# A change to a kernel

A Trainium2 kernel in raw Bass. Each change is traced through the code before it is run; then its result is given, and at the end why.

## The inputs

From the reference program:

~~~python
D_MODEL = 2048
BATCH = 1
SEQ = 512
DEPTH = 1
DEC_BATCH = 1
DEC_SEQ = 32
PAST_LEN = 128
CHUNK = 64
EPS = 1e-6
NEG = -1e30
GLA_HEADS = 4
GLA_DK = D_MODEL // 2 // GLA_HEADS
GLA_DV = D_MODEL // GLA_HEADS
GLA_GATE_RANK = 16
GLA_TAU = 16.0
SWA_HEADS = 16
SWA_KV_HEADS = 4
SWA_GROUP = SWA_HEADS // SWA_KV_HEADS
SWA_HEAD_DIM = 64
SWA_WINDOW = 128
SWA_BACK_CHUNKS = SWA_WINDOW // CHUNK
N_MEM = 256
MEM_HEADS = 4
MEM_HEAD_DIM = 256
REL_BUCKETS = 32
REL_MAX_DIST = 128
PEER_HEADS = 8
PEER_N_KEYS = 128
PEER_N_EXPERTS = PEER_N_KEYS * PEER_N_KEYS
PEER_QDIM = 256
PEER_TOPK = 16
PEER_BLOCK = 128
IN_SIZES = (GLA_HEADS * GLA_DK, GLA_HEADS * GLA_DK, GLA_HEADS * GLA_DV, GLA_HEADS * GLA_DV, GLA_GATE_RANK,
            SWA_HEADS * SWA_HEAD_DIM, SWA_KV_HEADS * SWA_HEAD_DIM, SWA_KV_HEADS * SWA_HEAD_DIM,
            MEM_HEADS * MEM_HEAD_DIM, 3 * D_MODEL)
IN_TOTAL = sum(IN_SIZES)
kernel_name = 'hybrid_stream_gla_swa_mem_peer'
~~~

The reference program's inputs, by name, type and shape:

~~~text
x_prompt: float32 [1, 512, 2048]
x_sample: float32 [1, 32, 2048]
mem_prompt: float32 [1, 256, 2048]
cache_mem_k: float32 [1, 1, 256, 4, 256]
cache_mem_v: float32 [1, 1, 256, 4, 256]
cache_swa_k: float32 [1, 1, 128, 4, 64]
cache_swa_v: float32 [1, 1, 128, 4, 64]
state_gla: float32 [1, 1, 4, 256, 512]
g_mix: float32 [1, 2048]
w_in: float32 [1, 2048, 14864]
w_gla_a2: float32 [1, 16, 1024]
b_gla_a: float32 [1, 1024]
g_gla_o: float32 [1, 512]
w_gla_o: float32 [1, 2048, 2048]
swa_sinks: float32 [1, 16]
w_swa_o: float32 [1, 1024, 2048]
g_mem: float32 [1, 2048]
w_mem_kv: float32 [1, 2048, 2048]
w_mem_o: float32 [1, 1024, 2048]
w_out: float32 [1, 2048, 2048]
rel_table: float32 [32, 16]
g_ffn: float32 [1, 2048]
w_peer_q: float32 [1, 2048, 2048]
g_peer_q: float32 [1, 256]
peer_keys: float32 [1, 8, 2, 128, 128]
peer_u: float32 [1, 16384, 2048]
peer_v: float32 [1, 16384, 2048]
g_final: float32 [2048]
~~~

## The kernel

This version passes the check below. Parts that the changes do not touch are left out, as marked.

~~~python
import math
from contextlib import ExitStack
import numpy as np
import concourse.bass as bass
from concourse import mybir
F32 = mybir.dt.float32
F32R = mybir.dt.float32r
U32 = mybir.dt.uint32
ALU = mybir.AluOpType
ACT = mybir.ActivationFunctionType
AX_X = mybir.AxisListType.X
P = 128
D_MODEL = 2048
KD = D_MODEL // P
SEQ, DEC_SEQ = 512, 32
T = SEQ + DEC_SEQ
HALF = T // 2
HALVES = ((0, HALF), (HALF, HALF))
N_MEM = 256
# ... lines 20 to 23 left out
GLA_HEADS, GLA_DK, GLA_DV, GLA_RANK, GLA_TAU = 4, 256, 512, 16, 16.0
SWA_HEADS, SWA_KV, SWA_GROUP, SWA_HD, SWA_WINDOW = 16, 4, 4, 64, 128
BAND = SWA_WINDOW + CHUNK
MEM_HEADS, MEM_HD = 4, 256
REL_BUCKETS, REL_MAX_DIST = 32, 128
PEER_HEADS, N_KEYS, PEER_HD, TOPK = 8, 128, 256, 16
PIECE_K = 8
PIECE = PIECE_K * P
RING = 4
# ... lines 33 to 37 left out
TD = 416
SPARSE = T - TD
SLOTS = PEER_HEADS * TOPK
VSET = 4
N_SETS = N_KEYS // VSET
SET_PIECES = VSET * KD // PIECE_K
# ... lines 44 to 47 left out
PIECES_UP = N_KEYS * 2
# ... lines 49 to 55 left out
AT_UP = AT_PQ + PIECES_SQUARE
AT_DOWN = AT_UP + PIECES_UP
# ... lines 58 to 80 left out
G_MIX, G_MEM, G_FFN, G_FINAL, G_GLA, G_PEER, G_ALL = 0, 16, 32, 48, 64, 68, 70
# ... lines 82 to 84 left out
        self.first = list(ahead)
# ... lines 86 to 119 left out
class Core:
    def __init__(self, nc, ctx, io):
        self.nc, self.io = nc, io
        self.ps = ctx.enter_context(nc.psum_tensor("ps", [P, 8, 512], F32))
# ... lines 124 to 127 left out
        self.gain = ctx.enter_context(nc.sbuf_tensor("gain_sb", [P, G_ALL], F32))
# ... lines 129 to 140 left out
        self.ones = self.const[:, C_ONES:C_ONES + P]
        self.eps = self.const[:, C_EPS:C_EPS + 1]
    def sem(self, name):
        return self.ctx.enter_context(self.nc.semaphore(name))
# ... lines 145 to 187 left out
    def use_piece(self, pe, slot, i, blocks, first_k=0, frees=True):
        pe.wait_ge(self.split_done, i + 1)
        held(pe)
        for kk, (accs, his, los, first, last, *more) in enumerate(blocks, first_k):
            before, done = more or (None, None)
            if before and needed(before[1]):
                pe.wait_ge(before[0], before[1])
                held(pe)
            at = self.halves_at(slot)
            hi = self.whi[:, at, kk * P:(kk + 1) * P]
            lo = self.wlo[:, at, kk * P:(kk + 1) * P]
            for acc, x in zip(accs, his):
                pe.matmul(acc, hi, x, start=first, stop=False)
            for acc, x in zip(accs, los):
                pe.matmul(acc, hi, x, start=False, stop=False)
            for acc, x in zip(accs, his):
                mm = pe.matmul(acc, lo, x, start=False, stop=last)
            if done:
                mm.then_inc(done, 1)
        if frees:
            mm.then_inc(self.piece_used, 1)
    def acc(self, buf, halves=HALVES):
        return [self.ps[:, 2 * buf + h, 0:n] for h, (_, n) in enumerate(halves)]
    def acc_view(self, buf, rows=P):
        return self.ps[0:rows, 2 * buf:2 * buf + 2, 0:HALF]
def halves_of(x):
    return x.rearrange("p (h t) -> p h t", h=2)
def parts(x, k, halves=HALVES):
    return [x[:, k, t0:t0 + n] for t0, n in halves]
class Norm:
    def __init__(self, core, ctx, name, x, n_chunks, n, gain_at, hi, lo, bank, x_ready, x_value=16):
        nc = core.nc
        sb = lambda s, shape: ctx.enter_context(nc.sbuf_tensor(f"{name}_{s}", shape, F32))
        self.core, self.x, self.n_chunks, self.n, self.gain_at = core, x, n_chunks, n, gain_at
        self.hi, self.lo = hi, lo
        self.sq, self.std, self.rstd = sb("sq", [P, 2, n]), sb("std", [P, n]), sb("rstd", [P, n])
# ... lines 224 to 226 left out
        self.sq_ready, self.sq_used = core.sem(f"{name}_sq_ready"), core.sem(f"{name}_sq_used")
        self.std_ready, self.rstd_ready = core.sem(f"{name}_std_ready"), core.sem(f"{name}_rstd_ready")
        self.scaled = core.sem(f"{name}_scaled")
# ... lines 230 to 232 left out
        self.sum = [core.ps[:, bank + j, 0:h] for j in range(2)]
        self.sum_view = core.ps[:, bank:bank + 2, 0:h]
        self.halves = ((0, h), (h, h))
# ... lines 236 to 240 left out
    def square(self, act, k):
        act.wait_ge(self.x_ready, self.x_value(k))
        if needed(k - 1):
            act.wait_ge(self.sq_used, k - 1)
        act.activation(self.sq[:, k % 2, :], self.x[:, k, :], ACT.Square).then_inc(self.sq_ready, 1)
    def root(self, act):
        act.wait_ge(self.sq_used, self.n_chunks)
        act.activation(self.std[:, :].rearrange("p (h t) -> p h t", h=2), self.sum_view, ACT.Sqrt,
                       bias=self.core.eps, scale=1.0 / (self.n_chunks * P)).then_inc(self.std_ready, 1)
# ... lines 250 to 256 left out
    def add_square(self, pe, k, slot, first, last):
        pe.wait_ge(self.sq_ready, k + 1)
        held(pe)
        for out, (t0, n) in zip(self.sum, self.halves):
            mm = pe.matmul(out, self.core.ones, self.sq[:, slot, t0:t0 + n], start=first, stop=last)
        mm.then_inc(self.sq_used, 1)
# ... lines 263 to 265 left out
    def invert(self, dve):
        dve.wait_ge(self.std_ready, 1)
        dve.reciprocal(self.rstd[:, :], self.std[:, :]).then_inc(self.rstd_ready, 1)
    def scale(self, dve, out=None):
        dve.wait_ge(self.rstd_ready, 1)
        g = lambda k: self.core.gain[:, self.gain_at + k:self.gain_at + k + 1]
        def rest(k):
            dve.wait_ge(self.hi_ready, k + 1)
            dve.tensor_tensor(self.lo[:, k, :], self.tmp[:, k % 2, :], self.hi[:, k, :].bitcast(F32),
                              ALU.subtract).then_inc(self.lo_ready, 1)
        for k in range(self.n_chunks):
            if self.four_ready and k % 4 == 0:
                dve.wait_ge(self.four_ready[k // 4], 16)
            if out is None:
                if needed(k - 1):
                    dve.wait_ge(self.lo_ready, k - 1)
            if out is not None:
                dve.scalar_tensor_tensor(out[:, k, :], self.x[:, k, :], g(k), self.rstd[:, :], ALU.mult,
                                         ALU.mult).then_inc(self.scaled, 1)
                continue
            dve.scalar_tensor_tensor(self.tmp[:, k % 2, :], self.x[:, k, :], g(k), self.rstd[:, :],
                                     ALU.mult, ALU.mult).then_inc(self.scaled, 1)
            if k:
                rest(k - 1)
        if out is None:
            rest(self.n_chunks - 1)
class Beside:
    def __init__(self, core, name, hi, lo, at, func, to, pieces=2):
        self.core, self.hi, self.lo, self.at, self.func, self.to = core, hi, lo, at, func, to
        self.pieces = pieces
        self.ready, self.stored = core.sem(f"{name}_ready"), core.sem(f"{name}_stored")
    def stage(self, ctx, name):
        self.out = ctx.enter_context(self.core.nc.sbuf_tensor(f"{name}_beside", [P, T], F32, side="right"))
    def piece(self, pe, n, phase, piece, lo_ready=None, acc=3, after=None):
        after = n if after is None else after
# ... lines 301 to 303 left out
        before = lambda k: (lo_ready[0], lo_ready[1] + k // lo_ready[2] + 1) if lo_ready else None
# ... lines 305 to 311 left out
        piece = k0 // PIECE_K
# ... lines 313 to 320 left out
        for piece in range(self.pieces):
# ... lines 322 to 332 left out
def stage_memory_kv(core, h_hi, h_lo, kv, kv_stored):
    nc, io = core.nc, core.io
    FOUR, SQUARES, X_SUM, X_SCALE, POOL_FIRST = 4, 3, 6, 7, RING
    with ExitStack() as ctx:
# ... lines 337 to 339 left out
        squares, std, rstd = sb("squares", [P, N_MEM]), sb("std", [P, N_MEM]), sb("rstd", [P, N_MEM])
# ... lines 341 to 343 left out
        tmp_ready, hi_ready, lo_ready, sq_ready = sem("tmp_ready"), sem("hi_ready"), sem("lo_ready"), sem("sq_ready")
        sq_added, sum_ready, std_ready, rstd_ready = sem("sq_added"), sem("sum_ready"), sem("std_ready"), sem("rstd_ready")
# ... lines 346 to 353 left out
        added = total = core.ps[:, 6, 0:N_MEM]
        sq = lambda k: x[:, k, :]
# ... lines 356 to 362 left out
        def _(sp):
            part = lambda n: slice(FOUR * n, FOUR * n + FOUR)
# ... lines 365 to 400 left out
        def _(act):
# ... lines 402 to 419 left out
            for b in range(MEM_BLOCKS):
                for piece in range(2):
# ... lines 422 to 428 left out
                    if piece == 0:
                        for k in x_squares_of(b):
                            square_x(k)
                        if b == X_SCALE:
                            act.wait_ge(sum_ready, 2)
                            act.activation(halves_of(x_std[:, :]), x_total, ACT.Sqrt, bias=core.eps,
                                           scale=1.0 / D_MODEL).then_inc(std_ready, 1)
# ... lines 436 to 440 left out
                if b == 0:
                    act.wait_ge(core.const_loaded, 16)
                    act.wait_ge(sum_ready, 1)
                    act.activation(std[:, :], total, ACT.Sqrt, bias=core.eps,
                                   scale=1.0 / D_MODEL).then_inc(std_ready, 1)
# ... lines 446 to 448 left out
        def _(dve):
# ... lines 450 to 460 left out
            def add(k, total, square, result, ready, done):
# ... lines 462 to 498 left out
class Winograd:
# ... lines 500 to 510 left out
        self.core, self.hi, self.lo, self.stage, self.at = core, hi, lo, stage, at
# ... lines 512 to 516 left out
        self.copied, self.added = sem("copied"), sem("added")
# ... lines 518 to 545 left out
        first, rest = slice(0, HALF), slice(HALF, T)
# ... lines 547 to 602 left out
        first, rest = slice(0, HALF), slice(HALF, T)
# ... lines 604 to 631 left out
    def result(self, dve, name, n, stored):
        first, rest = slice(0, HALF), slice(HALF, T)
        m0, m1 = 2 * (n % 2), 2 * (n % 2) + 1
        part = lambda m, t: self.stage[:, m, t]
        bank = lambda p: self.core.ps[:, p, 0:HALF]
        to, a, p, after = {
            "u2": (part(m0, rest), part(m0, first), 4, None), "u3": (part(m1, first), part(m0, rest), 0, "u2"),
            "u4": (part(m0, rest), part(m0, rest), 1, "u3"), "c22": (part(m1, rest), part(m1, first), 1, "u3"),
            "c21": (part(m1, first), part(m1, first), 2, "c22"), "c11": (part(m0, first), part(m0, first), 5, "u2"),
            "c12": (part(m0, rest), part(m0, rest), 6, "u4")}[name]
# ... lines 642 to 751 left out
        core.shift = 7 * PAIRS - 4 * PAIRS
def stage_gla(core, later, rows_out, second):
    nc, io = core.nc, core.io
    KC, VC = GLA_DK // P, GLA_DV // P
    NP = SEQ // P
    PAIRS = [(n * P, P) for n in range(NP)] + [(SEQ, DEC_SEQ)]
    ps, ident = core.ps, core.ident
    with ExitStack() as ctx:
        sb = lambda name, shape: ctx.enter_context(nc.sbuf_tensor(f"gla_sb_{name}", shape, F32))
        a_low, a2, bias = second.a_low, second.a2, second.bias
# ... lines 762 to 777 left out
        ssq, std, inv = sb("ssq", [P, NP + 1]), sb("std", [P, NP + 1]), sb("inv", [P, NP + 1])
        silu, o_tok = r, v_tok
        squares = z_min
# ... lines 781 to 787 left out
        GROUP, GROUPS = second.GROUP, len(second.loaded)
# ... lines 789 to 796 left out
        blocks = [f"{b}" for b in range(NP)]
# ... lines 798 to 824 left out
        def _(sp):
# ... lines 826 to 852 left out
            def pieces(h):
# ... lines 854 to 992 left out
        def _(act):
# ... lines 994 to 996 left out
            def head(h):
# ... lines 998 to 1002 left out
                for c in range(KC):
                    if c:
                        act.wait_ge(dve_s.sem, dve_s.at("min1", h))
                    act.activation(halves_of(z_abs[:, c, :]), core.acc_view(c), ACT.Abs,
                                   bias=bias[:, c:c + 1]).then_inc(*act_s.did(f"abs{c}"))
# ... lines 1008 to 1044 left out
                for b, (t0, w) in enumerate(PAIRS):
# ... lines 1046 to 1050 left out
                    act.wait_ge(act_s.sem, act_s.at(name_of("sq", b), h))
                    held(act)
                    act.activation(std[0:w, b:b + 1], ssq[0:w, b:b + 1], ACT.Sqrt, bias=core.eps[0:w],
                                   scale=1.0 / GLA_DV).then_inc(*act_s.did(name_of("std", b)))
                    act.wait_ge(dve_s.sem, dve_s.at(name_of("inv", b), h))
                    held(act)
                    act.activation(o_tok[0:w, b, :], o, ACT.Copy,
                                   scale=inv[0:w, b:b + 1]).then_inc(*act_s.did(name_of("o", b)))
# ... lines 1059 to 1080 left out
        def _(dve):
            def head(h):
# ... lines 1083 to 1183 left out
                for c in range(VC):
                    gain = core.gain[:, G_GLA + c:G_GLA + c + 1]
                    dve.scalar_tensor_tensor(out[:, c, SEQ:T], ps[:, 5, c * DEC_SEQ:(c + 1) * DEC_SEQ], gain,
                                             silu[:, c, SEQ:T], ALU.mult, ALU.mult)
                    last = dve.scalar_tensor_tensor(out[:, c, 0:SEQ], ps[:, c, 0:SEQ], gain,
                                                    silu[:, c, 0:SEQ], ALU.mult, ALU.mult)
                last.then_inc(*dve_s.did("out"))
            def invert(b, h):
                w = PAIRS[b][1]
                dve.wait_ge(act_s.sem, act_s.at(name_of("std", b), h))
                held(dve)
                dve.reciprocal(inv[0:w, b:b + 1], std[0:w, b:b + 1]).then_inc(*dve_s.did(name_of("inv", b)))
# ... lines 1196 to 1223 left out
def stage_swa(core, later, rows_out, memory_head):
    nc, io = core.nc, core.io
    ps, ident = core.ps, core.ident
    NB = len(BLOCKS)
    N_REL = BAND + CHUNK - 1
    with ExitStack() as ctx:
        sb = lambda name, shape: ctx.enter_context(nc.sbuf_tensor(f"swa_sb_{name}", shape, F32))
        table, buckets = sb("table", [REL_BUCKETS, SWA_HEADS]), sb("buckets", [REL_BUCKETS, N_REL])
        rows = sb("rows", [SWA_HEADS, N_REL])
        bias = sb("bias", [P, SWA_KV * 2, BAND])
# ... lines 1234 to 1331 left out
        def _(pe):
# ... lines 1333 to 1369 left out
            def weighted(u, g):
# ... lines 1371 to 1375 left out
                for pair in range(2):
                    for j, w in enumerate(widths):
                        if u == N_CHUNKS and j == 0:
                            values = cache_v[g % 2]
                        else:
                            tile = max(u - 2, 0) if j == 0 else u
                            values = v_tok[0:w, tile:tile + 2, :]
# ... lines 1383 to 1529 left out
def stage_memory(core, later, rows_out, side, first):
    nc, io = core.nc, core.io
    ps, ident = core.ps, core.ident
    TILES = [(t0, P) for t0 in range(0, SEQ, P)] + [(SEQ, DEC_SEQ)]
    NT, KC, MC = len(TILES), MEM_HD // P, N_MEM // P
    SIDE_AT = 2
    with ExitStack() as ctx:
# ... lines 1537 to 1562 left out
        scale = MEM_HD ** -0.5
# ... lines 1564 to 1593 left out
        def _(pe):
# ... lines 1595 to 1614 left out
            def weighted(u, h):
# ... lines 1616 to 1620 left out
                values = v_tok if u < NT - 1 else cache_v[h % 2]
# ... lines 1622 to 1654 left out
        def _(act):
            def exps(u, h):
# ... lines 1657 to 1661 left out
                act.activation(p[0:n, u % 2, :], ps[0:n, u % 2, 0:N_MEM], ACT.Exp,
                                         bias=neg_max[0:n, u % 2:u % 2 + 1], scale=scale,
# ... lines 1664 to 1736 left out
class Rows:
    def __init__(self, core, ctx):
        self.rows = ctx.enter_context(core.nc.sbuf_tensor("rows_out", [P, 4, T], F32))
# ... lines 1740 to 1744 left out
class Side:
    GROUP = 2
# ... lines 1747 to 1751 left out
        self.bias = right("bias", [P, GLA_DK // P])
# ... lines 1753 to 1757 left out
    def load(self, sp, source):
        rows = source.rearrange("b p t -> p b t")
# ... lines 1760 to 1770 left out
class SplitLoad:
    REST = ((BR_AHEAD, 12), (12, KD))
    def __init__(self, core, name, first, second, source):
        self.core, self.ahead, self.loaded = core, core.br_loaded, [core.sem(f"{name}_loaded{s}") for s in range(len(self.REST))]
        self.hi_ready, self.lo_ready = core.sem(f"{name}_hi_ready"), core.sem(f"{name}_lo_ready")
        self.first, self.second, self.source = first, second, source.rearrange("b p t -> p b t")
# ... lines 1777 to 1782 left out
    def halves(self, x):
# ... lines 1784 to 1804 left out
def stage_merge(core, merged_hi, merged_lo, terms):
    nc, io = core.nc, core.io
    with ExitStack() as ctx:
        ctx.enter_context(nc.sbuf_tensor("br_hi_place", [P, KD, T], F32R))
        lo = ctx.enter_context(nc.sbuf_tensor("br_lo", [P, KD, T], F32R))
        gate, other = terms[:, 0:3, :], terms[:, 3:5, :]
        part = ctx.enter_context(nc.sbuf_tensor("br_part", [P, 2, T], F32))
# ... lines 1812 to 1847 left out
                    act.wait_ge(dve_s.sem, dve_s.at("part" if b == 2 else f"y{b}", j))
# ... lines 1849 to 1864 left out
                act.wait_ge(dve_s.sem, dve_s.at("sum", j))
# ... lines 1866 to 1874 left out
                    dve.wait_ge(dve_s.sem, dve_s.at("sum", j - 2))
# ... lines 1876 to 1883 left out
                dve.tensor_tensor(terms, y1, halves_of(other[:, 1, :]), ALU.add).then_inc(*dve_s.did("part"))
# ... lines 1885 to 1888 left out
                dve.tensor_tensor(acc, acc, terms, ALU.add).then_inc(*dve_s.did("sum"))
# ... lines 1890 to 1892 left out
def stage_output_and_query(core, hi, lo):
    nc, io = core.nc, core.io
    with ExitStack() as ctx:
        x = ctx.enter_context(nc.sbuf_tensor("oq_x", [P, KD, T], F32))
        stage = ctx.enter_context(nc.sbuf_tensor("oq_stage", [P, 4, T], F32))
        x_loaded, added = core.sem("oq_x_loaded"), core.sem("oq_added")
# ... lines 1899 to 1901 left out
        norm = Norm(core, ctx, "ffn", x, KD, T, G_FFN, hi, lo, 6, added, lambda k: k + 1)
        block = ctx.enter_context(nc.Block())
        rows = lambda name: io[name].rearrange("b p t -> p b t")
        squares, squares_sum = core.acc_view(2), norm.tmp[:, 0, :]
# ... lines 1906 to 1992 left out
        def _(dve):
            def add_square(k):
                dve.wait_ge(norm.sq_ready, k + 1)
                square = halves_of(norm.sq[:, k % 2, :])
                if k == 0:
                    dve.tensor_copy(squares, square).then_inc(norm.sq_used, 1)
                    return
                dve.wait_ge(norm.sq_used, k)
                dve.tensor_tensor(halves_of(squares_sum) if k == KD - 2 else squares, squares, square,
                                  ALU.add).then_inc(norm.sq_used, 1)
# ... lines 2003 to 2012 left out
NT = len(TILES)
SPARSE_TILE, SHORT = 3, TD - 3 * P
class Up:
    def __init__(self, core, ctx, hi, lo):
        self.core, self.hi, self.lo = core, hi, lo
        self.out = ctx.enter_context(core.nc.sbuf_tensor("up_out", [P, 2, TD], F32))
        self.ready = core.sem("up_ready")
# ... lines 2020 to 2029 left out
        for piece in range(2):
            self.piece(pe, n, phase, piece)
    def scalar(self, act, pair, parity):
# ... lines 2033 to 2041 left out
        act.dma_start(row(self.core.io["up"], n), self.out[:, parity, :]).then_inc(self.stored[parity], 16)
class Sparse:
# ... lines 2044 to 2046 left out
        self.core = core
        self.expert, self.weight = sb("expert", [P, SLOTS], U32), sb("weight", [P, SLOTS])
        self.dot = self.coef = sb("dot", [P, SLOTS])
        first = sb("first", [P, 2 * VSET * TD])
# ... lines 2051 to 2060 left out
    def gather(self, pool, table, buf, s, used):
        if needed(s - GATHERS + 1):
            pool.wait_ge(used, s - GATHERS + 1)
# ... lines 2064 to 2075 left out
    def add_down(self, dve, buf, s):
# ... lines 2077 to 2083 left out
        dve.scalar_tensor_tensor(self.token_rows, buf[:, s % GATHERS, :], c, self.token_rows, ALU.mult,
                                 ALU.add).then_inc(self.summed, 1)
def stage_select(core, up, sparse):
    nc, io = core.nc, core.io
    ps = core.ps
    KC = PEER_HD // P
    K2 = TOPK * TOPK
    with ExitStack() as ctx:
        sb = lambda name, shape, dt=F32: ctx.enter_context(nc.sbuf_tensor(f"sel_sb_{name}", shape, dt))
        q, qn, sq = sb("q", [P, KC, T]), sb("qn", [P, KC, T]), sb("sq", [P, KC, T])
        std, rstd = sb("std", [P, T]), sb("rstd", [P, T])
# ... lines 2095 to 2109 left out
        pe_s = Steps(sem("pe"), ["sum", "scores"])
        act_s = Steps(sem("act"), ["sc", "sc_s", "sq", "std", "e"], ["sq", "std"])
        dve_s = Steps(sem("dve"), ["max1", "idx1", "rep", "max2", "idx2", "rstd", "qn0", "qn1", "cand", "bmax1",
# ... lines 2113 to 2125 left out
        def _(pe):
            def sums(h):
                pe.wait_ge(act_s.sem, act_s.at("sq", h))
# ... lines 2129 to 2133 left out
                mm.then_inc(*pe_s.did("sum"))
# ... lines 2135 to 2170 left out
        def _(act):
# ... lines 2172 to 2175 left out
            def square(h):
                act.wait_ge(q_loaded, 16 * (h + 1))
                held(act)
                act.activation(sq[:, :, :], q[:, :, :], ACT.Square).then_inc(*act_s.did("sq"))
            def root(h):
                act.wait_ge(pe_s.sem, pe_s.at("sum", h))
                held(act)
                act.activation(halves_of(std[:, :]), core.acc_view(0), ACT.Sqrt, bias=core.eps,
                               scale=1.0 / PEER_HD).then_inc(*act_s.did("std"))
            def head(h, last=False):
# ... lines 2186 to 2189 left out
                act.activation(sc[:, 0:8, :],
                               ps[:, 2:4, :].rearrange("p b (u k) -> p (b u) k", k=N_KEYS),
                               ACT.Copy).then_inc(*act_s.did("sc"))
                act.activation(sc[0:SHORT, 8:10, :],
                               ps[0:SHORT, 4, 0:2 * N_KEYS].rearrange("p (u k) -> p u k", k=N_KEYS),
                               ACT.Copy).then_inc(*act_s.did("sc_s"))
# ... lines 2196 to 2223 left out
        def _(dve):
# ... lines 2225 to 2227 left out
            def normalize(h):
                dve.wait_ge(act_s.sem, act_s.at("std", h))
# ... lines 2230 to 2232 left out
                dve.reciprocal(rstd[:, :], std[:, :]).then_inc(*dve_s.did("rstd"))
                dve.wait_ge(dve_s.sem, dve_s.at("rstd", h))
                dve.wait_ge(q_loaded, 16 * (h + 1))
                held(dve)
                for c in range(KC):
                    dve.scalar_tensor_tensor(qn[:, c, :], q[:, c, :], core.gain[:, G_PEER + c:G_PEER + c + 1],
                                             rstd[:, :], ALU.mult, ALU.mult).then_inc(*dve_s.did(f"qn{c}"))
            def head(h, last=False):
# ... lines 2241 to 2270 left out
                dve.tensor_tensor(cand[:, :, :].rearrange("p n (i j) -> p n i j", j=TOPK),
                                            top[:, :, 0, :].unsqueeze(3).to_broadcast(shape),
                                            top[:, :, 1, :].unsqueeze(2).to_broadcast(shape), ALU.add).then_inc(*dve_s.did("cand"))
# ... lines 2274 to 2312 left out
                for part in range(2):
                    dve.tensor_tensor(grid(part), rank[:, part].unsqueeze(3).to_broadcast(shape),
                                                iota16.unsqueeze(1).unsqueeze(1).to_broadcast(shape), ALU.is_equal).then_inc(*dve_s.did(f"hot{part}"))
                dve.wait_ge(dve_s.sem, at_step("hot1"))
                held(dve)
                for part in range(2):
                    dve.tensor_tensor(grid(part), grid(part),
                                                top_f[:, :, part, :].unsqueeze(2).to_broadcast(shape), ALU.mult).then_inc(*dve_s.did(f"val{part}"))
# ... lines 2321 to 2324 left out
                for part in range(2):
                    dve.tensor_reduce(at(part), grid(part), AX_X, ALU.add).then_inc(*dve_s.did(f"id{part}"))
                dve.wait_ge(act_s.sem, act_s.at("e", h) - (2 if last else 0))
                held(dve)
                dve.tensor_reduce(total[:, :], e[:, :, :], AX_X, ALU.add).then_inc(*dve_s.did("total"))
                dve.wait_ge(dve_s.sem, at_step("total"))
                held(dve)
                dve.reciprocal(inv[:, :], total[:, :]).then_inc(*dve_s.did("inv"))
# ... lines 2333 to 2340 left out
            dve.scalar_tensor_tensor(sparse.expert[:, :], chosen[:, SPARSE_TILE, 0, :], float(N_KEYS),
                                     chosen[:, SPARSE_TILE, 1, :], ALU.mult, ALU.add)
            dve.tensor_copy(sparse.weight[:, :], chosen[:, SPARSE_TILE, 2, :])
def stage_gates(core, up, sparse, hi, lo):
    nc, io = core.nc, core.io
    ps = core.ps
    GROUP, BANKS = 4, 2
# ... lines 2348 to 2350 left out
    with ExitStack() as ctx:
        sb = lambda name, shape, dt=F32: ctx.enter_context(nc.sbuf_tensor(f"g_sb_{name}", shape, dt))
        rows, cols = sb("rows", [P, BANKS, GROUP, N_KEYS]), sb("cols", [P, BANKS, GROUP, N_KEYS])
        g = sb("g", [P, 2, N_KEYS, G_TILE])
        ident_r = sb("ident", [P, P], F32R)
        buf = sb("u_rows", [P, GATHERS, D_MODEL])
# ... lines 2357 to 2362 left out
        def _(sp):
            core.load_pieces(sp, AT_UP_GATES + RING, AT_DOWN + RING)
        @block.gpsimd
        def _(pool):
            s = 0
            for n, i in enumerate(range(AT_UP_GATES + AHEAD, AT_DOWN + AHEAD)):
# ... lines 2369 to 2376 left out
        def _(pe):
            pe.wait_ge(ident_ready, 1)
            for k in range(KD):
                to = ps[:, k // 4, (k % 4) * P:(k % 4 + 1) * P]
                pe.matmul(to, hi[:, k, TD:T], ident_r[:, :], start=True, stop=False)
                mm = pe.matmul(to, lo[:, k, TD:T], ident_r[:, :], start=False, stop=True)
            mm.then_inc(sparse.x_ready, 1)
            def tile(q):
# ... lines 2385 to 2387 left out
                for n in range(STEPS):
# ... lines 2389 to 2396 left out
                    for t in range(GROUP):
                        mm = pe.matmul(ps[:, 4 + n % 2, t * N_KEYS:(t + 1) * N_KEYS], rows[:, n % 2, t, :],
# ... lines 2399 to 2404 left out
        def _(dve):
            s = 0
            for group in range(TD // GROUP):
                if needed(group - 1):
                    dve.wait_ge(product, group - 1)
                for t in range(GROUP):
                    token = GROUP * group + t
                    of = lambda c: sparse.turned[:, c, token:token + 1]
                    dve.tensor_scalar(rows[:, group % 2, t, :], iota, of(0), of(2), ALU.is_equal, ALU.mult)
# ... lines 2414 to 2423 left out
        def _(act):
            act.activation(ident_r[:, :], core.ident, ACT.Copy).then_inc(ident_ready, 1)
            act.dma_start(sparse.first_up[:, :, :], io["up"].rearrange("b p t -> p b t")[:, 0:VSET, :]
                          ).then_inc(sparse.first_up_loaded, 16)
            for q in range(G_TILES):
                parity = q % 2
                if needed(q // 2):
                    act.wait_ge(stored[parity], 16 * (q // 2))
                for n in range(STEPS):
# ... lines 2433 to 2435 left out
                    act.activation(g[:, parity, :, at:at + GROUP].rearrange("p c t -> p t c"),
                                   ps[:, 4 + n % 2, :].rearrange("p (t c) -> p t c", t=GROUP), ACT.Copy
                                   ).then_inc(copied, 1)
                    if n == STEPS - 1:
                        act.wait_ge(copied, STEPS * (q + 1))
                        act.dma_start(io["gate"][q], g[:, parity, :, :]).then_inc(stored[parity], 16)
                        act.activation(sparse.first_gate[:, q, :].rearrange("p (c t) -> p c t", t=G_TILE),
                                       g[:, parity, 0:VSET, :], ACT.Copy).then_inc(sparse.first_gate_copied, 1)
                    for p in UP_AFTER[n]:
                        if p % 2:
                            b = UP_SELECT + UP_TILE * q + p // 2
                            up.scalar(act, b // 2, b % 2)
def stage_experts(core, sparse, up_blocks):
    nc, io = core.nc, core.io
    ps = core.ps
    LAST = N_SETS - 1
# ... lines 2452 to 2457 stand in the diff
    FIRST_REST_AT = {j: (c,) for c, j in enumerate((10, 11, 12, 13))}
    with ExitStack() as ctx:
        sb = lambda name, shape, dt=F32: ctx.enter_context(nc.sbuf_tensor(f"ex_{name}", shape, dt))
        up = [sparse.first_up, sb("up", [P, VSET, TD])]
        gate = [sparse.first_gate, sb("gate", [P, G_TILES, VSET * G_TILE])]
        c_all = sb("c", [P, VSET, TD])
        c_hi, c_lo = sb("c_hi", [P, 2 * VSET, TD], F32R), sb("c_lo", [P, 2 * VSET, TD], F32R)
        y = sb("y", [P, KD, T])
        buf = sb("v_rows", [P, GATHERS, D_MODEL])
        squares = sb("squares", [P, T])
# ... lines 2468 to 2474 stand in the diff
        block_ready, added = sem("block_ready"), sem("added")
        copied_by_act, tokens_added = sem("copied_by_act"), sem("tokens_added")
        norm = Norm(core, ctx, "last", y, KD, T, G_FINAL, None, None, 0, added,
                    lambda k: KD * LAST + k + 1)
        block = ctx.enter_context(nc.Block())
        rows = lambda name: io[name].rearrange("b p t -> p b t")
        down_at = lambda G: SET_PIECES * G + AT_DOWN
        add_block = lambda s: 3 * (s % DOWN_SLOTS) + 1
        add_piece = lambda s: SET_PIECES * (FIRST_ADDS + s // DOWN_SLOTS) + add_block(s) // 2
        @block.sync
        def _(sp):
            for parity in range(2):
                sp.wait_ge(sparse.gates_stored[parity], 16 * ((G_TILES + 1 - parity) // 2))
                sp.wait_ge(up_blocks.stored[parity], 16 * (N_KEYS // 2))
            for n in range(4):
                sp.dma_start(y[:, 4 * n:4 * n + 4, :], rows("x2")[:, 4 * n:4 * n + 4, :]).then_inc(y_loaded[n], 16)
# ... lines 2491 to 2499 stand in the diff
                pool.wait_ge(sparse.gates_stored[parity], 16 * ((G_TILES + 1 - parity) // 2))
            s = 0
            for i in range(AT_DOWN + AHEAD, N_PIECES):
                while s < SLOTS and add_piece(s - GATHERS) + 2 <= i - AT_DOWN - RING:
                    sparse.gather(pool, "v", buf, s, sparse.summed)
                    s += 1
                if i == AT_DOWN + AHEAD:
# ... lines 2507 to 2532 stand in the diff
                    core.use_piece(pe, (AT_DOWN + piece) % RING, down_at(G) + piece, blocks)
            def both(q):
                values(2 * q, 0)
                values(2 * q + 1, 1)
            rounds(pe, SPARSE_SETS // 2, both)
            values(SPARSE_SETS, 0)
            pe.wait_ge(copied_by_act, 1)
            for k in range(KD):
# ... lines 2541 to 2555 stand in the diff
                parity = G % 2
                if needed(G - 1):
                    act.wait_ge(weighed, VSET * (G - 1))
                act.dma_start(up[parity][:, :, :], rows("up")[:, VSET * G:VSET * (G + 1), :]
                              ).then_inc(terms_loaded[parity], 16)
                act.dma_start(gate[parity][:, :, :].rearrange("p q (c t) -> p q c t", c=VSET),
                              io["gate"].rearrange("q p c t -> p q c t")[:, :, VSET * G:VSET * (G + 1), :]
                              ).then_inc(terms_loaded[parity], 16)
            for G in range(N_SETS):
                for c in range(VSET):
                    s = VSET * (G % 2) + c
                    act.wait_ge(weighed, VSET * G + c + 1)
                    if needed(G - 1):
                        act.wait_ge(core.piece_used, down_at(G - 1))
                    act.activation(c_hi[:, s, :], c_all[:, c, :], ACT.Copy).then_inc(hi_done, 1)
                if G == 0:
                    for parity in range(2):
                        act.wait_ge(sparse.gates_stored[parity], 16 * ((G_TILES + 1 - parity) // 2))
                        act.wait_ge(up_blocks.stored[parity], 16 * (N_KEYS // 2))
                    load_terms(1)
                    act.wait_ge(sparse.dotted, SLOTS)
                    act.activation(sparse.coef[:, :], sparse.dot[:, :], ACT.Gelu).then_inc(sparse.gelu_done, 1)
                    act.wait_ge(added, KD // 2)
                if G + 2 < N_SETS:
                    load_terms(G + 2)
                if G == SPARSE_SETS + 1:
# ... lines 2582 to 2602 stand in the diff
            def weigh(G, c):
                parity = G % 2
                if G == 0 and c == 0:
                    dve.wait_ge(sparse.first_up_loaded, 16)
                    dve.wait_ge(sparse.first_gate_copied, G_TILES)
                elif c == 0:
                    dve.wait_ge(terms_loaded[parity], 32 * ((G + 1) // 2))
                if needed(G):
                    dve.wait_ge(lo_done, VSET * (G - 1) + c + 1)
                dve.tensor_tensor(by_tile(c_all[:, c, :]), by_tile(up[parity][:, c, :]),
                                  gate[parity][:, :, c * G_TILE:(c + 1) * G_TILE], ALU.mult).then_inc(weighed, 1)
            def rest(G, c):
# ... lines 2615 to 2629 stand in the diff
                rest(0, c - 1)
            rest(0, VSET - 1)
            s = 0
            for G in range(N_SETS):
                for j in range(KD):
                    if j % 2 == 0:
                        dve.wait_ge(block_ready, SET_PIECES * G + j // 2 + 1)
                    else:
                        dve.wait_ge(core.piece_used, down_at(G) + j // 2 + 1)
                    if needed(G):
# ... lines 2640 to 2646 stand in the diff
                            weigh(G + 1, c)
# ... lines 2648 to 2654 stand in the diff
                                          ALU.mult).then_inc(sparse.coef_done, 1)
                    if j % 3 == 1 and s < SLOTS and G >= FIRST_ADDS:
                        sparse.add_down(dve, buf, s)
                        s += 1
                if G == SPARSE_SETS + 1:
                    dve.wait_ge(summed_or_turned, 1)
                    for n in range(4):
                        at = y[:, 4 * n:4 * n + 4, TD:T]
# ... lines 2663 to 2675 stand in the diff
        with ExitStack() as ctx:
            hi = ctx.enter_context(core.nc.sbuf_tensor("h_hi", [P, KD, T], F32R))
            lo = ctx.enter_context(core.nc.sbuf_tensor("h_lo", [P, KD, T], F32R))
            with ExitStack() as norm_ctx:
                kv = norm_ctx.enter_context(core.nc.sbuf_tensor("mem_kv_stage", [P, 2, N_MEM], F32))
                kv_stored = [core.sem(f"mem_kv_stored{u}") for u in range(2)]
                stage_memory_kv(core, hi, lo, kv, kv_stored)
                stage_input_projection(core, hi, lo, kv_stored, rows_out)
            later = Beside(core, "later", hi, lo, AT_LATER, ACT.Copy, core.io["proj"][IN_BLOCKS - LATER:])
            later.stage(right, "later")
            with ExitStack() as memory_ctx:
                memory_head = MemoryHead(core, memory_ctx)
                stage_swa(core, later, rows_out, memory_head)
                second = Side(core, right)
                stage_memory(core, later, rows_out, second, memory_head)
        stage_gla(core, later, rows_out, second)
def stage_peer(core):
    with ExitStack() as kept:
        sparse = Sparse(core, kept)
        with ExitStack() as ctx:
# ... lines 2696 to 2700 left out
            sparse.turned = ctx.enter_context(core.nc.sbuf_tensor("sp_turned", [P, 3, TD], F32))
# ... lines 2702 to 2705 left out
def build(nc, shapes):
# ... lines 2707 to 2710 left out
    scratch = {
# ... lines 2712 to 2716 left out
        "up": [N_KEYS, P, TD]}
# ... lines 2718 to 2721 left out
        core = Core(nc, ctx, io)
# ... lines 2723 to 2730 left out
def weight_pieces(w_mem_kv, w_in, w_gla_o, w_swa_o, w_mem_o, w_out, w_peer_q, peer_u, peer_v):
    out = np.empty((N_PIECES, P, PIECE_K, P), np.float32)
    sizes = [GLA_HEADS * GLA_DK] * 2 + [GLA_HEADS * GLA_DV] * 2 + [
        GLA_RANK, SWA_HEADS * SWA_HD, SWA_KV * SWA_HD, SWA_KV * SWA_HD, MEM_HEADS * MEM_HD, 3 * D_MODEL]
    gq, gk, gv, gr, ga, sq, sk, sv, mq, gates = np.split(w_in, np.cumsum(sizes)[:-1], axis=1)
    ga = np.concatenate([ga, np.zeros((D_MODEL, P - GLA_RANK), np.float32)], axis=1)
    w_all = np.concatenate([ga, gq, gk, gv, gr, sq, mq, sk, sv, gates], axis=1)
# ... lines 2738 to 2748 left out
    out[AT_UP:AT_DOWN] = u.reshape(-1, P, PIECE_K, P)
    v = peer_v.reshape(P, N_SETS, VSET, SET_PIECES, 2, P).transpose(1, 3, 0, 4, 2, 5)
    out[AT_DOWN:] = v.reshape(-1, P, PIECE_K, P)
    return out.reshape(N_PIECES, P, PIECE)
def shape_constants():
# ... lines 2754 to 2757 left out
    c[:, C_TRI:C_TRI + P] = np.triu(np.ones((P, P)))
# ... lines 2759 to 2819 left out
~~~

## The check

Each version is built for the chip and then run in the instruction-level simulator with its race detector on. The run must end, and the outputs must be finite and agree with the reference within bounds. A version can fail by a data race, a semaphore race, a deadlock, NaN or inf, wrong values, a read of memory that it has not written, or a refusal by the build. The simulator fills memory that was never written with NaN and refuses most reads of bytes that still belong to an earlier tile.

## Change 1, to the kernel above

~~~diff
--- before.py
+++ after.py
@@ -2452,6 +2452,8 @@
     SPARSE_SETS = -(-SLOTS // DOWN_SLOTS)
     FIRST_ADDS = 1
     POOL_SCALED, STORES = 6, ((6, 9), (9, 12), (12, 14), (14, KD))
+    CUT, TWICE = TD // 2, KD // 2
+    BEHIND = 5
     WEIGH_AT = {j: (c,) for c, j in enumerate((0, 2, 4, 6))}
     REST_AT = {j: (c,) for c, j in enumerate((8, 9, 11, 12))}
     FIRST_WEIGH_AT = {j: (c,) for c, j in enumerate((8, 9, 10, 11))}
@@ -2468,7 +2470,9 @@
         sem = lambda name: core.sem(f"ex_{name}")
         summed_or_turned = sem("summed_or_turned")
         out_stored, pool_scaled = sem("stored"), sem("pool_scaled")
-        rstd = core.acc_view(1)
+        later_part, first_part = slice(CUT, T), slice(0, CUT)
+        part_sum = [ps[:, 0, 0:T - CUT], ps[:, 1, 0:CUT]]
+        part_rstd = [ps[:, 2, 0:T - CUT], ps[:, 3, 0:CUT]]
         y_loaded = [sem(f"y_loaded{n}") for n in range(4)]
         terms_loaded = [sem(f"terms_loaded{s}") for s in range(2)]
         weighed, hi_done, lo_done = sem("weighed"), sem("hi_done"), sem("lo_done")
@@ -2491,9 +2495,16 @@
                 if n < AHEAD:
                     core.load_piece(sp, (AT_DOWN + n) % RING, AT_DOWN + RING + n)
             core.load_pieces(sp, AT_DOWN + RING + AHEAD, N_PIECES)
+            for first, end in ((POOL_SCALED, POOL_SCALED + BEHIND), (POOL_SCALED + BEHIND, KD)):
+                sp.wait_ge(norm.scaled, end - POOL_SCALED)
+                sp.dma_start(rows("y")[:, first:end, later_part], y[:, first:end, later_part]).then_inc(out_stored, 16)
+            sp.wait_ge(pool_scaled, POOL_SCALED)
+            sp.dma_start(rows("y")[:, 0:POOL_SCALED, later_part], y[:, 0:POOL_SCALED, later_part]
+                         ).then_inc(out_stored, 16)
             for first, end in ((0, 3), (3, POOL_SCALED)):
-                sp.wait_ge(pool_scaled, end)
-                sp.dma_start(rows("y")[:, first:end, :], y[:, first:end, :]).then_inc(out_stored, 16)
+                sp.wait_ge(pool_scaled, POOL_SCALED + end)
+                sp.dma_start(rows("y")[:, first:end, first_part], y[:, first:end, first_part]
+                             ).then_inc(out_stored, 16)
         @block.gpsimd
         def _(pool):
             for parity in range(2):
@@ -2507,26 +2518,28 @@
                     pool.wait_ge(lo_done, VSET)
                 core.split_piece(pool, i % RING, i, i // RING)
             pool.wait_ge(copied_by_act, 1 + POOL_SCALED)
-            pool.wait_ge(norm.rstd_ready, 1)
-            for k in range(POOL_SCALED):
-                pool.tensor_tensor(y[:, k, :], y[:, k, :], norm.rstd[:, :], ALU.mult).then_inc(pool_scaled, 1)
+            for n, part in enumerate((later_part, first_part)):
+                pool.wait_ge(norm.rstd_ready, n + 1)
+                for k in range(POOL_SCALED):
+                    pool.tensor_tensor(y[:, k, part], y[:, k, part], norm.rstd[:, part], ALU.mult
+                                       ).then_inc(pool_scaled, 1)
         @block.tensor
         def _(pe):
-            def values(G, parity):
+            def values(G, parity, pieces=range(SET_PIECES), t0=0, t1=TD):
                 first = isinstance(G, int) and G <= 1
                 if isinstance(G, int) and G == 1:
                     pe.wait_ge(added, KD * G - 3)
                 if not first:
                     pe.wait_ge(lo_done, VSET * G + VSET)
                     held(pe)
-                for piece in range(SET_PIECES):
+                for piece in pieces:
                     blocks = []
                     for half in range(2):
                         j = 2 * piece + half
                         free = (added, KD * G + j - 3)
                         for c in range(VSET):
                             s = VSET * parity + c
-                            blocks.append(([ps[:, 4 + j % 4, 0:TD]], [c_hi[:, s, :]], [c_lo[:, s, :]], c == 0,
+                            blocks.append(([ps[:, 4 + j % 4, t0:t1]], [c_hi[:, s, t0:t1]], [c_lo[:, s, t0:t1]], c == 0,
                                            c == VSET - 1, (lo_done, VSET * G + c + 1) if first and j == 0 else
                                            free if c == 0 else None,
                                            block_ready if c == VSET - 1 and half == 0 else None))
@@ -2541,15 +2554,30 @@
                 mm = pe.transpose(ps[:, k // 4, (k % 4) * P:(k % 4 + 1) * P],
                                   buf[:, 0, k * P:(k + 1) * P], core.ident)
             mm.then_inc(summed_or_turned, 1)
-            for G in range(SPARSE_SETS + 1, N_SETS):
+            for G in range(SPARSE_SETS + 1, LAST):
                 values(G, G % 2)
-            pe.wait_ge(norm.sq_used, KD - 1)
-            for out, (t0, n) in zip(norm.sum, norm.halves):
-                pe.matmul(out, core.ones, squares[:, t0:t0 + n], start=True, stop=False)
-            pe.wait_ge(norm.sq_ready, KD)
-            for out, (t0, n) in zip(norm.sum, norm.halves):
-                mm = pe.matmul(out, core.ones, norm.sq[:, (KD - 1) % 2, t0:t0 + n], start=False, stop=True)
-            mm.then_inc(summed_or_turned, 1)
+            values(LAST, LAST % 2, range(TWICE // 2))
+            values(LAST, LAST % 2, range(TWICE // 2, SET_PIECES), CUT, TD)
+            def first_tokens(j):
+                if j >= TWICE + 4:
+                    pe.wait_ge(added, KD * LAST + KD + (j - 4 - TWICE) + 1)
+                piece = j // 2
+                core.use_piece(pe, (AT_DOWN + piece) % RING, down_at(LAST) + piece, [
+                    ([ps[:, 4 + j % 4, 0:CUT]], [c_hi[:, VSET * (LAST % 2) + c, 0:CUT]],
+                     [c_lo[:, VSET * (LAST % 2) + c, 0:CUT]], c == 0, c == VSET - 1, None,
+                     block_ready if c == VSET - 1 else None)
+                    for c in range(VSET)], first_k=VSET * (j % 2), frees=False)
+            def add_up(n, part, used, ready):
+                pe.wait_ge(norm.sq_used, used)
+                pe.matmul(part_sum[n], core.ones, squares[:, part], start=True, stop=False)
+                pe.wait_ge(norm.sq_ready, ready)
+                pe.matmul(part_sum[n], core.ones, norm.sq[:, 1, part], start=False, stop=True
+                          ).then_inc(summed_or_turned, 1)
+            first_tokens(TWICE)
+            add_up(0, later_part, KD - 1, KD)
+            for j in range(TWICE + 1, KD):
+                first_tokens(j)
+            add_up(1, first_part, KD + TWICE - 2, KD + TWICE)
         @block.scalar
         def _(act):
             def load_terms(G):
@@ -2582,21 +2610,43 @@
                     act.wait_ge(sparse.summed, SLOTS)
                     act.activation(buf[:, 0, :], sparse.token_rows, ACT.Copy).then_inc(copied_by_act, 1)
             act.activation(norm.std[:, 0:1], core.eps, ACT.Sqrt)
-            for k in range(KD):
+            for k in range(TWICE):
                 norm.square(act, k)
                 if k < POOL_SCALED:
                     act.wait_ge(norm.sq_ready, k + 1)
                     act.activation(y[:, k, :], y[:, k, :], ACT.Copy, scale=core.gain[:, G_FINAL + k:G_FINAL + k + 1]
                                    ).then_inc(copied_by_act, 1)
-            act.wait_ge(summed_or_turned, 2)
-            act.activation(halves_of(norm.std[:, :]), norm.sum_view, ACT.Sqrt, bias=core.eps,
-                           scale=1.0 / D_MODEL).then_inc(norm.std_ready, 1)
-            act.wait_ge(norm.rstd_ready, 1)
-            act.activation(rstd, halves_of(norm.rstd[:, :]), ACT.Copy).then_inc(copied_by_act, 1)
+            def square(k, part):
+                act.activation(norm.sq[:, k % 2, part], y[:, k, part], ACT.Square).then_inc(norm.sq_ready, 1)
+            def root(n, part):
+                act.wait_ge(summed_or_turned, n + 2)
+                act.activation(norm.std[:, part], part_sum[n], ACT.Sqrt, bias=core.eps,
+                               scale=1.0 / D_MODEL).then_inc(norm.std_ready, 1)
+            def copy_rstd(n, part):
+                act.wait_ge(norm.rstd_ready, n + 1)
+                act.activation(part_rstd[n], norm.rstd[:, part], ACT.Copy).then_inc(copied_by_act, 1)
+            for k in range(TWICE, KD):
+                act.wait_ge(added, KD * LAST + k + 1)
+                act.wait_ge(norm.sq_used, k - 1)
+                square(k, later_part)
+            for k in range(TWICE, KD):
+                act.wait_ge(added, KD * LAST + TWICE + k + 1)
+                if k == TWICE + 1:
+                    act.wait_ge(summed_or_turned, 2)
+                else:
+                    act.wait_ge(norm.sq_used, KD - 1 if k == TWICE else TWICE + k - 2)
+                square(k, first_part)
+                if k == TWICE:
+                    root(0, later_part)
+                if k == TWICE + 2:
+                    copy_rstd(0, later_part)
+            root(1, first_part)
+            copy_rstd(1, first_part)
             for first, end in STORES:
-                act.wait_ge(norm.scaled, end - POOL_SCALED)
-                act.dma_start(rows("y")[:, first:end, :], y[:, first:end, :]).then_inc(out_stored, 16)
-            act.wait_ge(out_stored, 16 * (2 + len(STORES)))
+                act.wait_ge(norm.scaled, KD - POOL_SCALED + end - POOL_SCALED)
+                act.dma_start(rows("y")[:, first:end, first_part], y[:, first:end, first_part]
+                              ).then_inc(out_stored, 16)
+            act.wait_ge(out_stored, 16 * (5 + len(STORES)))
         @block.vector
         def _(dve):
             by_tile = lambda ap: ap.rearrange("p (q t) -> p q t", t=G_TILE)
@@ -2615,15 +2665,22 @@
                 dve.wait_ge(hi_done, VSET * G + c + 1)
                 dve.tensor_tensor(c_lo[:, VSET * (G % 2) + c, :], c_all[:, c, :],
                                   c_hi[:, VSET * (G % 2) + c, :].bitcast(F32), ALU.subtract).then_inc(lo_done, 1)
-            def add_square(k):
+            def add_square(k, part=slice(0, T)):
                 dve.wait_ge(norm.sq_ready, k + 1)
                 if k == 1:
                     dve.tensor_tensor(squares[:, :], norm.sq[:, 0, :], norm.sq[:, 1, :],
                                       ALU.add).then_inc(norm.sq_used, 2)
                     return
-                dve.wait_ge(norm.sq_used, k)
-                dve.tensor_tensor(squares[:, :], squares[:, :], norm.sq[:, k % 2, :],
+                dve.wait_ge(norm.sq_used, k if k < KD else k - 1)
+                dve.tensor_tensor(squares[:, part], squares[:, part], norm.sq[:, k % 2, part],
                                   ALU.add).then_inc(norm.sq_used, 1)
+            def invert(n, part):
+                dve.wait_ge(norm.std_ready, n + 1)
+                dve.reciprocal(norm.rstd[:, part], norm.std[:, part]).then_inc(norm.rstd_ready, 1)
+            def scale(n, k, part):
+                dve.wait_ge(copied_by_act, 1 + POOL_SCALED + n + 1)
+                dve.scalar_tensor_tensor(y[:, k, part], y[:, k, part], core.gain[:, G_FINAL + k:G_FINAL + k + 1],
+                                         part_rstd[n], ALU.mult, ALU.mult).then_inc(norm.scaled, 1)
             weigh(0, 0)
             for c in range(1, VSET):
                 weigh(0, c)
@@ -2640,7 +2697,8 @@
                         dve.wait_ge(added, KD * (G - 1) + j + 1)
                     elif j % 4 == 0:
                         dve.wait_ge(y_loaded[j // 4], 16)
-                    dve.tensor_tensor(y[:, j, 0:TD], ps[:, 4 + j % 4, 0:TD], y[:, j, 0:TD],
+                    dense = slice(CUT if G == LAST and j >= TWICE else 0, TD)
+                    dve.tensor_tensor(y[:, j, dense], ps[:, 4 + j % 4, dense], y[:, j, dense],
                                       ALU.add).then_inc(added, 1)
                     if G < LAST:
                         for c in (WEIGH_AT if G else FIRST_WEIGH_AT).get(j, ()):
@@ -2648,7 +2706,7 @@
                         for c in (REST_AT if G else FIRST_REST_AT).get(j, ()):
                             rest(G + 1, c)
                     elif j >= 2:
-                        add_square(j - 1)
+                        add_square(j - 1, later_part if j > TWICE else slice(0, T))
                     if G == 0 and j == KD - 1:
                         dve.wait_ge(sparse.gelu_done, 1)
                         dve.tensor_tensor(sparse.coef[:, :], sparse.coef[:, :], sparse.weight[:, :],
@@ -2663,13 +2721,21 @@
                         dve.tensor_tensor(at, ps[:, n, :].rearrange("p (k t) -> p k t", t=SPARSE), at,
                                           ALU.add).then_inc(tokens_added, 1)
             dve.wait_ge(tokens_added, 4)
-            dve.wait_ge(norm.std_ready, 1)
-            dve.reciprocal(norm.rstd[:, :], norm.std[:, :]).then_inc(norm.rstd_ready, 1)
-            dve.wait_ge(copied_by_act, 1 + POOL_SCALED + 1)
+            for j in range(TWICE, KD):
+                dve.wait_ge(block_ready, SET_PIECES * N_SETS + (j - TWICE) + 1)
+                dve.tensor_tensor(y[:, j, first_part], ps[:, 4 + j % 4, first_part], y[:, j, first_part],
+                                  ALU.add).then_inc(added, 1)
+                if j > TWICE:
+                    add_square(TWICE + j - 1, first_part)
+                if j == TWICE + 1:
+                    invert(0, later_part)
+                if j >= TWICE + 3:
+                    scale(0, POOL_SCALED + j - TWICE - 3, later_part)
+            for k in range(POOL_SCALED + BEHIND, KD):
+                scale(0, k, later_part)
+            invert(1, first_part)
             for k in range(POOL_SCALED, KD):
-                dve.scalar_tensor_tensor(halves_of(y[:, k, :]), halves_of(y[:, k, :]),
-                                         core.gain[:, G_FINAL + k:G_FINAL + k + 1], rstd, ALU.mult,
-                                         ALU.mult).then_inc(norm.scaled, 1)
+                scale(1, k, first_part)
 def stage_attention(core):
     with ExitStack() as kept, ExitStack() as right:
         rows_out = Rows(core, kept)
~~~

### Trace

1. The diff, hunk by hunk.
- Constants: `CUT` = 208, `TWICE` = 8, `BEHIND` = 5; T = 544, TD = 416, `LAST` = 31, `SET_PIECES` = 8, `RING` = 4.
- `rstd = core.acc_view(1)` is replaced by `later_part` = 208:544, `first_part` = 0:208, `part_sum` in banks 0, 1 and `part_rstd` in banks 2, 3.
- SP: five stores of `y` in place of two, gated by `norm.scaled` and `pool_scaled`.
- Pool: scales chunks 0 to 5 twice, once per part, 12 increments of `pool_scaled`.
- PE: `values` takes pieces and a column range; the last set is split; `first_tokens` and `add_up` are new; banks 4 to 7, 0, 1.
- ACT: squares per part, `root`, `copy_rstd`, stores of `first_part`, final wait on 9 stores.
- DVE: `add_square` per part, `invert`, `scale`.
- DVE main loop: narrower add for j ≥ 8 of the last set.
- DVE tail: eight more adds interleaved with squares, inverts and scales.

2. Weight slots. `first_tokens(j)` calls `use_piece` with slot `(AT_DOWN + piece) % RING` for pieces 4 to 7, four slots of a ring of 4. These are the last pieces (`out[AT_DOWN:]` ends the table), so no later load or split overwrites their ring slots. The halves are found through `halves_at(slot)`, whose lines are left out; whether four split pieces are held at once cannot be read. `first_k=VSET * (j % 2)` picks kk 0 to 3 or 4 to 7, the same index as the block list of `values`. `frees=False` keeps `piece_used` at its old count. `if before and needed(...)` accepts `before` = None.

3. Counts of `added`, with B = 496. The main loop gives B+j+1 after add j and ends at B+16; tail add j gives B+j+9. ACT waits `KD * LAST + TWICE + k + 1` = B+k+9: matches. PE waits `KD * LAST + KD + (j - 4 - TWICE) + 1` = B+j+5 for j ≥ 12, which is tail add j−4, the last reader of bank 4 + j%4. `block_ready` stands at 256 after the main sets; `first_tokens(8)` gives 257, and DVE waits 256 + (j−8) + 1 = 257 at j = 8 and 264 at j = 15.

4. Banks 4 to 7 for `first_tokens` with j = 8 to 11, which have no `added` wait. Is bank 4 written while DVE still reads it? `first_tokens(8)` writes `ps[:, 4, 0:CUT]`. On PE it follows `values(LAST, …, CUT, TD)` directly. The last wait on `added` in that call is `free = (added, KD * G + j - 3)` at j = 15: B+12, meaning main adds up to j = 11 are done. Main add j = 12 reads `ps[:, 4 + 12 % 4, dense]` = bank 4, columns 208:416, and raises `added` to B+13. It needs only `block_ready` of piece 6, so it runs while PE works on pieces 6 and 7. The only wait inside `use_piece` is `pe.wait_ge(self.split_done, i + 1)` for piece 4, long met. So nothing orders the PE write of bank 4 columns 0:208 against the DVE read of bank 4 columns 208:416. The bytes are disjoint, and `start=True` clears bits, not data, so the sums would survive. The Trainium skill, page "PSUM — Partial Sum Buffer", states that two engines on one bank and quadrant at once raise a collision error even at different addresses, and that PSUM must be guarded by bank. Both accesses span all 128 partitions. DVE can lag here: between adds it runs `add_square(j - 1)`, which waits on ACT's `norm.sq_ready`. This pair is unordered in one bank: a bank conflict.

5. The same question for j = 9, 10, 11. These follow `add_up(0, later_part, 15, 16)`. Its wait `norm.sq_ready` ≥ 16 follows ACT's `square(15, later_part)`, which waited `added` ≥ B+16, so all main adds are complete. Banks 5 to 7 are closed by that wait. Only `first_tokens(TWICE)` stands ahead of it. In the other direction, tail add 8 reads bank 4 after `block_ready` 257, and the next PE write to bank 4 waits for B+17.

6. `norm.sq_used`. `add_square(1)` gives 2; `add_square(k)` gives k+1 up to k = 14, so 15. The main loop passes `later_part` from j = 9, k = 8, matching ACT's `square(k, later_part)` from k = 8. In the tail k = 16 to 22 waits k−1 and gives k. `sq_ready` for first-part chunk k' is k'+9, and `add_square(k'+8)` waits k'+9 with slot parity equal. `add_up(1, first_part, 22, 24)`: 22 is the last DVE add, 24 is ACT's chunk 15 in slot 1. All reachable.

7. Reuse of `norm.sq` slots. First-part k = 8 writes slot 0, columns 0:208, after `sq_used` ≥ 15. k = 9 writes slot 1, columns 0:208, after `summed_or_turned` ≥ 2, which follows PE's wait on 15. k = 10 waits 16, the add of chunk 8; k = 15 waits 21, the add of chunk 13. Each slot's reader is done first. `squares[:, later_part]` read by PE and `squares[:, first_part]` written by DVE are disjoint SBUF columns.

8. Deadlock? ACT's `root(0)` waits `summed_or_turned` ≥ 2, which needs `sq_used` 15 and `sq_ready` 16, both earlier. It comes after first-part square 8, which needs tail add 8, which needs `first_tokens(8)`, issued ahead of `add_up(0)`. DVE's `invert(0)` at j = 9 needs `root(0)`; `copy_rstd(0)` at k = 10 needs that invert; `scale(0, 6)` at j = 11 waits `copied_by_act` ≥ 8 (1 + 6 + 1), given by `copy_rstd(0)`, which needs square 10 and so add 10 and `sq_used` 16. No cycle.

9. Banks 0 to 3. `part_sum` is 336 and 208 wide, within 512. ACT reads bank 0 while PE writes banks 1 and 4 to 7. ACT writes bank 3 while DVE reads bank 2. `scale` has one PSUM tensor input, legal on DVE; Pool reads SBUF `norm.rstd` only. The sparse adds from banks 0 to 3 precede the last-set adds in DVE's strict FIFO queue, which PE's waits cover.

10. Scaling and stores. `scale(0, k)` for k = 6 to 15 writes `y[:, k, later_part]` after ACT's squares of those columns, through `copied_by_act` ≥ 8 behind `root(0)`. SP waits `scaled` 5 and 10, `pool_scaled` 6, 9, 12. ACT waits 10 + end − 6 = 13, 16, 18, 20. Stores number 5 + 4 = 9, and the final wait is 144. The stored regions tile `y` once.

11. Weighing. Counts, values and coverage agree in steps 3 and 6 to 10, and the wait order is free of cycles. One fault remains, from step 4: `first_tokens(8)` writes bank 4 with nothing ordering it after main add 12's read of that bank. It is unordered on every schedule, although an overlap in time is only possible, and a detector that goes by bytes would pass it. `halves_at` is unseen. The forecast is a PSUM bank conflict.

Verdict before the run: it fails with a data race (chance of passing: 40 in 100).

### Result

The version failed with a data race.

~~~text
PsumBankConflict: PSUM bank conflict (core 0): PE WRITE(ps) and the earlier DVE READ(ps) both use PSUM bank 4, partitions 0-31, and nothing orders them: the earlier instruction is DVE instruction #4226 and engine PE is only synchronized with DVE instructions through #4224.
Prior Instruction I-34881 : DVE TensorTensor wait:S[ex_added]>=493 out=[dt.float32@ex_y_set+6736:[[8704, 128], [1, 208]]] in=[dt.float32@ps_set+2256:[[4096, 128], [1, 208]], dt.float32@ex_y_set+6736:[[8704, 128], [1, 208]]] op=AluOpType.add  update:S[ex_added]++1
Current Instruction I-31703 :  PE Matmult out=[dt.float32@ps_set+2048:[[4096, 128], [1, 208]]] in=[dt.float32r@ex_c_hi_set+1664:[[3328, 128], [1, 208]], dt.float32r@w_hi_set:[[4096, 128], [1, 128]]] start_tensor_calc=True stop_tensor_calc=False tile_size=(128, 128) tile_position=(0, 0) 
~~~

## Trying a fix

Step 4 found this. The prior `added>=493` is 480 + 13, and `ps` offset 2256 is 4·512 + 208: main add 12, DVE #4226. The matmul at 2048, width 208, is `first_tokens(8)`. `if j >= TWICE + 4:` skips its wait for B+13.

~~~diff
--- before.py
+++ after.py
@@ -2560,6 +2560,5 @@
             values(LAST, LAST % 2, range(TWICE // 2, SET_PIECES), CUT, TD)
             def first_tokens(j):
-                if j >= TWICE + 4:
-                    pe.wait_ge(added, KD * LAST + KD + (j - 4 - TWICE) + 1)
+                pe.wait_ge(added, KD * LAST + KD + (j - 4 - TWICE) + 1)
                 piece = j // 2
                 core.use_piece(pe, (AT_DOWN + piece) % RING, down_at(LAST) + piece, [
~~~

The formula is B+j+5 for every j: at j = 8 it gives B+13, main add 12; at 9 to 11 it gives B+14 to B+16. From 12 on nothing changes. Add 12 needs only PE work issued before `first_tokens(8)` and earlier squares, so no cycle arises. Banks 0 to 3 are ordered through `sq_used` and `rstd_ready`. The remaining risk is `halves_at`, unseen: the four last split pieces must all stay intact. Chance of passing: 86 in 100.

The patched version passed the check.

The run confirms the wait at its four new trips: no conflict, race or deadlock showed, and the values agree, so the last split pieces stayed intact in the simulator; nothing ran on a chip. It cures the fault. Only j = 8 needed it, since `add_up(0, later_part, KD - 1, KD)` already covers 9 to 11. Given up is the overlap of the first block of `first_tokens` with main add 12; main adds 13 to 15 read banks 5 to 7 and may still run beside it. No other printed place needs mending.

## Why change 1 failed

The Trainium skill, page "PSUM — Partial Sum Buffer", has two engines ordered per bank and quadrant, even on disjoint columns. Before the change all matmuls into banks 4 to 7 in the sets went through `values`, whose waits on `added` guarded each reuse: `free`, or for the first block of set 1 `pe.wait_ge(added, KD * G - 3)`. By that page, an overlap on a chip raises a collision error and the reader mostly gets wrong data (not run).

The trace in hindsight. Step 4 decided it, by counting PE's last wait on `added` against the adds that still had to read the bank. Its "It needs only `block_ready` of piece 6" is too strong: `add_square(10)` stands before main add 12 in DVE's queue and waits for ACT, which is the lag that the step then names.

Two statements of step 9 are false, without effect on the result. ACT does not write bank 3 while DVE reads bank 2: `copy_rstd(1, first_part)` waits for `norm.rstd_ready` ≥ 2, which `invert(1, first_part)` gives only after every `scale(0, …)` in DVE's queue. Nor does ACT read bank 0 while PE writes bank 1: `add_up(1, …)` waits for `norm.sq_used` ≥ 22, which needs a square that ACT issues after `root(0, later_part)`.

The result settles step 11's doubt that "a detector that goes by bytes would pass it": the check goes by bank and partitions. Step 2 left open whether four split pieces are held at once; the patched version changes only the wait and passes, so in the simulator the halves of pieces 4 to 7 were still in place.

To carry over. When a change adds a pass of matmuls over a PSUM bank, check the first trips of the new loop: each write needs to be ordered against every access of another engine to the same bank and quadrant, the last reads of the preceding loop included, even where the columns are disjoint.
